# A change to a kernel

A Trainium2 kernel in raw Bass. Each change is traced through the code before it is run; then its result is given, and at the end why.

## The inputs

From the reference program:

~~~python
D_MODEL = 1024
BATCH = 1
SEQ = 256
DEPTH = 1
RET_HEADS = 4
RET_QK_DIM = 128
RET_V_DIM = 256
RET_CHUNK = 128
RET_QK_W = RET_HEADS * RET_QK_DIM
RET_V_W = RET_HEADS * RET_V_DIM
NA_HEADS = 8
NA_HEAD_DIM = 64
NA_W = NA_HEADS * NA_HEAD_DIM
GRID_W = 64
NA_WIN_ROWS = 8
NA_WIN_COLS = 16
NA_Q_BLOCK_COLS = 16
NA_K_BLOCK_COLS = 32
NA_REL_ROWS = 2 * NA_WIN_ROWS - 1
NA_REL_COLS = 2 * NA_WIN_COLS - 1
D_FF = 2816
RMS_EPS = 1e-6
ROPE_BASE = 10000.0
NEG_INF = -1e30
MIX_SPLITS = (RET_QK_W, RET_QK_W, RET_V_W, RET_V_W, NA_W, NA_W, NA_W, D_MODEL, D_MODEL)
MIX_IN_W = sum(MIX_SPLITS)
DEPTH_2 = 2
N_MIXERS = 2
N_A = (DEPTH_2 + 1) // 2
N_B = DEPTH_2 // 2
WIDTH = 3 * D_MODEL // 2
LRU_HEADS = 12
LRU_BLOCK = WIDTH // LRU_HEADS
CONV_A = 4
CONV_B = 3
LRU_C = 8.0
NORM_EPS = 1e-6
_drawn_inputs = setup_inputs
def setup_inputs(seed=0):
    out = dict(first_inputs(seed))
    for name, value in second_inputs(seed + 1).items():
        if name != "x":
            out[name + "_2"] = value
    return out
def setup_inputs(seed=0):
    import zlib
    import numpy as np
    out = dict(_drawn_inputs(seed))
    spreads = {}
    factors = {'na_rel_bias': 8.0,
     'ffn2_post_norm': 3.031,
     'norm_g_2': 3.491,
     'a_conv_b_2': 3.123,
     'a_gate_b_2': 8.0,
     'final_g_2': 2.836}
    for name, (base, spread) in spreads.items():
        noise = np.random.default_rng([zlib.crc32(name.encode()), seed]).standard_normal(out[name].shape)
        drawn = base * np.exp(spread * noise) if base else spread * noise
        out[name] = __import__('jax').numpy.asarray(drawn.astype(out[name].dtype))
    for name, factor in factors.items():
        out[name] = (out[name] * factor).astype(out[name].dtype)
    return out
~~~

## The kernel

This version passes the check below. Parts that the changes do not touch are left out, as marked.

~~~python
from contextlib import ExitStack
import numpy as np
import concourse.bass as bass
from concourse import mybir
F32 = mybir.dt.float32
F32R = mybir.dt.float32r
ALU = mybir.AluOpType
ACT = mybir.ActivationFunctionType
P = 128
S = 256
T = S // P
DM = 1024
KD = DM // P
# ... lines 14 to 16 left out
RH, RQ, RV = 4, 128, 256
# ... lines 18 to 29 left out
UNIT = 512
GROUP = 4 * UNIT
RING = 6
# ... lines 33 to 57 left out
    for _g in range(_n):
        if _name in CHUNKS_BEFORE and _g >= STRAIGHT:
            RELEASE.append(("chunk", CHUNKS_BEFORE[_name] + _g - STRAIGHT + 1))
        elif _name == "a_in" and _g >= A_STRAIGHT:
            RELEASE.append(("pair", _g - A_STRAIGHT + 1))
        elif _name == "b_in" and _g >= B_STRAIGHT:
            RELEASE.append(("b_half", 2 * (_g - B_STRAIGHT + 1)))
        elif _name == "mix_in" and _g in (4, 6):
            RELEASE.append(("acc0", FIRST_ACC[_name] + _g // 2 + 1))
        elif _name.endswith("_in") and _g % 2 or _name.endswith("_out") and _g == _n - 1:
            if _name == "ret_out":
                RELEASE.append(("ret", T))
            else:
                RELEASE.append(("acc", FIRST_ACC[_name] + (_g // 2 if _name.endswith("_in") else 0) + 1))
        else:
            RELEASE.append(("used", 1 + sum(kind == "used" for kind, _ in RELEASE)))
NORMS = [(0, False, 0.0, None), (1, True, 0.5, "f1_out"), (2, True, 1.0, "mix_out"), (3, True, 0.5, "f2_out"),
         (4, False, 1.0, "a_out"), (5, False, 1.0, "b_out")]
NEXT_GROUP = [FIRST_GROUP[name] for name in ("f1_in", "mix_in", "f2_in", "a_in", "b_in")] + [NG]
class Chain:
    def __init__(self, engine, semaphore):
        self.engine, self.semaphore, self.base, self.n = engine, semaphore, 0, 0
    def __call__(self, instruction):
        instruction.then_inc(self.semaphore, 1)
        self.n += 1
        self.engine.wait_ge(self.semaphore, self.base + self.n)
def build(nc, first_in, weights, x_turned_in, x_in, gain0_in, gains, rot_in, colmask_in, dist_in, decay_in, lam_in, bias_in, gate_w_in,
          gate_b_in, conv_a_in, conv_ab_in, conv_b_in, out):
    with ExitStack() as ctx:
        base = nc.sbuf_base + (-nc.sbuf_base) % 32
        cursor = [base]
        def at(name, shape, dt, offset):
            return nc.alloc_sbuf_tensor_at(name, shape, dt, offset=offset)
        def sb(name, shape, dt=F32):
            size = 4 * int(np.prod(shape[1:]))
            size += -size % 32
            tensor = at(name, shape, dt, cursor[0])
            cursor[0] += size
            return tensor
        def sem(name):
            return ctx.enter_context(nc.semaphore(name))
        w_lo = at("w_lo", [P, RING, GROUP], F32R, cursor[0])
        raw = sb("raw", [P, RING, GROUP])
        w_hi = sb("w_hi", [P, RING, GROUP], F32R)
        xT = sb("xT", [P, KD, 2, S], F32R)
        xT_hi, xT_lo = xT[:, :, 0], xT[:, :, 1]
        x = sb("x", [P, T, DM])
        gains_at = cursor[0]
        gain_post = sb("gain_post", [P, DM])
        gain_pre = sb("gain_pre", [P, DM])
        ident = sb("ident", [P, P])
        gain0 = sb("gain0", [P, KD])
        rot = sb("rot", [P, T, 3, 64])
        colmask = sb("colmask", [P, 3, KB])
        conv_a = sb("conv_a", [P, CH, 4])
        conv_ab = sb("conv_ab", [P, CH])
        conv_b = sb("conv_b", [P, CH, 3])
        gate_b = sb("gate_b", [P, CH, 2])
        logit = sb("logit", [P, 2 * RH + CH])
        ls = [sb(f"ls{i}", [P, 2 * RH + CH]) for i in range(5)]
        lrate = sb("lrate", [P, CH])
        lrate_half = sb("lrate_half", [P, CH])
        eps1 = sb("eps1", [P, 1])
        eps4 = sb("eps4", [P, 1])
        zero = sb("zero", [P, 1])
        spare = sb("spare", [P, 1])
        sumsq = sb("sumsq", [P, 4])
        std = sb("std", [P, 4])
        rstd = sb("rstd", [P, 4])
        rstd0 = sb("rstd0", [P, T])
        half_sums = sb("half_sums", [P, 2])
        half_bias = sb("half_bias", [P, 1])
        ret_sumsq = sb("ret_sumsq", [P, T, RH])
        ret_std = sb("ret_std", [P, T, RH])
        ret_rstd = sb("ret_rstd", [P, T, RH])
        neg_max = sb("neg_max", [P, UNITS])
        prob_sum = sb("prob_sum", [P, UNITS])
        prob_rec = sb("prob_rec", [P, UNITS])
        area = cursor[0] + (base - cursor[0]) % 1024
        temp_at = nc.sbuf_usable_end - 4 * T * DM - 64
        temp_at = temp_at() if callable(temp_at) else temp_at
        temp_at -= temp_at % 32
        assert temp_at - area >= 67584, temp_at - area
        tmp = at("tmp", [P, T, DM], F32, temp_at)
        x_turned = at("x_turned", [P, KD // 2, 2, S], F32, temp_at)
        hT_hi = at("hT_hi", [P, FF // P, S], F32R, area)
        hT_lo = at("hT_lo", [P, FF // P, S], F32R, area + 22528)
        silu_g = at("silu_g", [P, T, 256], F32, area + 45056)
        prod = at("prod", [P, 2, T, 256], F32, area + 47104)
        gate_c = at("gate_c", [P, 2, S], F32, area + 51200)
        prod_c = at("prod_c", [P, 2, S], F32, area + 53248)
        warm = at("warm", [P, P + 256], F32, area + 63488)
        rstd0_diag = at("rstd0_diag", [P, T, P], F32, area + 65536)
        rstd0_row = at("rstd0_row", [P, S], F32, area + 66560)
        nqT = at("nqT", [P, UNITS, P], F32, area)
        nkT = at("nkT", [P, NH // 2, S], F32, area + 8192)
        nv = at("nv", [P, T, NH * ND], F32, area + 12288)
        yretT_hi = at("yretT_hi", [P, KD, S], F32R, area)
        yretT_lo = at("yretT_lo", [P, KD, S], F32R, area + 24576)
        rqT = at("rqT", [P, RH, S], F32, area + 16384)
        rkT = at("rkT", [P, RH, S], F32, area + 20480)
        m_ret = at("m_ret", [P, T, DM], F32, area + 16384)
        rv_hi = at("rv_hi", [P, T, RH * RV], F32R, area + 24576)
        rv_lo = at("rv_lo", [P, T, RH * RV], F32R, gains_at)
        ynaT_hi = at("ynaT_hi", [P, NH // 2, S], F32R, area + 12288)
        ynaT_lo = at("ynaT_lo", [P, NH // 2, S], F32R, temp_at + 4096)
        decay = at("decay", [P, RH, T, S], F32, area + 32768)
        decay_lo = at("decay_lo", [P, RH, T, S], F32R, area + 32768)
        decay_hi = [at(f"decay_hi{h}", [P, T, S], F32R, place)
                    for h, place in enumerate((area + 53248, area + 55296, area, area + 2048))]
        m_na = at("m_na", [P, T, DM], F32, area + 32768)
        nqk_part = at("nqk_part", [P, T, 2, S], F32, area + 40960)
        y_ret = at("y_ret", [P, T, RH * RV], F32, area + 40960)
        nv_b = [at(f"nv_b{b}", [P, NH * ND], F32, place)
                for b, place in enumerate((area + 49152, area + 51200, area + 64512, temp_at + 2048))]
        stage = at("stage", [P, T, 512], F32, area + 53248)
        rot_b = at("rot_b", [P, T, 512], F32, area + 57344)
        dist = at("dist", [P, 2, T, S], F32, temp_at + 4096)
# ... lines 176 to 178 left out
        prob = at("prob", [P, 2, P], F32, temp_at)
        probT = at("probT", [P, 2, P], F32, temp_at + 1024)
# ... lines 181 to 184 left out
        a_stage = [at("a_stage0", [P, T, 512], F32, area + 63488), at("a_stage1", [P, T, 512], F32, temp_at)]
        yg_0 = at("yg_0", [P, 4, 512], F32, temp_at)
# ... lines 187 to 197 left out
        acc = ctx.enter_context(nc.psum_tensor("acc", [P, T, 2, UNIT], F32))
        aux = ctx.enter_context(nc.psum_tensor("aux", [P, 4, UNIT], F32))
# ... lines 200 to 210 left out
        acc_free_act = [sem(f"acc_free_act{t}") for t in range(T)]
        acc_free_dve = [sem(f"acc_free_dve{t}") for t in range(T)]
        gate_ready = [sem(f"gate_ready{t}") for t in range(T)]
        gate_chunk_full = sem("gate_chunk_full")
        chunk_full = sem("chunk_full")
        gate_part = sem("gate_part")
        up_part = sem("up_part")
        gate_summed = sem("gate_summed")
        up_summed = sem("up_summed")
        silu_ready = sem("silu_ready")
        prod_ready = sem("prod_ready")
        chunk_hi = sem("chunk_hi")
        chunk_lo = sem("chunk_lo")
        bank_full = sem("bank_full")
        bank_hi = sem("bank_hi")
        bank_free = sem("bank_free")
        consts_in = sem("consts_in")
        x_landed = [sem(f"x_landed{t}") for t in range(T)]
        turned_landed = [sem(f"turned_landed{j}") for j in range(KD // 2)]
        unit_landed = [sem(f"unit_landed{j}") for j in range(2)]
        unit_hi, unit_lo = sem("unit_hi"), sem("unit_lo")
        first_hi, turned_hi = sem("first_hi"), sem("turned_hi")
        part_landed = [sem(f"part_landed{g}") for g in range(1, 3)]
        ones_set = sem("ones_set")
        ident_ready = sem("ident_ready")
        gain0_landed = sem("gain0_landed")
        gains_in = sem("gains_in")
        post_std = sem("post_std")
        pre_std = sem("pre_std")
        sqrt_loaded = sem("sqrt_loaded")
        x_ready = sem("x_ready")
        xn_ready = sem("xn_ready")
        act_step = sem("act_step")
        dve_step = sem("dve_step")
        pool_step = sem("pool_step")
        eps_set = sem("eps_set")
        ls_neg = sem("ls_neg")
        ls_exp = sem("ls_exp")
        decay_arg = sem("decay_arg")
        decay_done = sem("decay_done")
        rv_hi_done = sem("rv_hi_done")
        decay_hi_done, decay_lo_done = sem("decay_hi_done"), sem("decay_lo_done")
        dist_in_s = sem("dist_in_s")
        bias_in_s = [sem(f"bias_in{i}") for i in range(2)]
        bias_ready = sem("bias_ready")
        pad_set = sem("pad_set")
        rot_done = sem("rot_done")
        s_full = sem("s_full")
        s_reduced = sem("s_reduced")
        p_ready = sem("p_ready")
        pT_full = sem("pT_full")
# ... lines 262 to 290 left out
        b_summed = sem("b_summed")
        b_y_ready = sem("b_y_ready")
        half_full = sem("half_full")
        x_half_ready = sem("x_half_ready")
        x_scaled_ready = sem("x_scaled_ready")
        half_summed = sem("half_summed")
        half_bias_ready = sem("half_bias_ready")
        last_rstd = sem("last_rstd")
        last_out_act = sem("last_out_act")
        last_out_dve = sem("last_out_dve")
        stored = sem("stored")
        def wait_acc_free(pe, t, n):
            a = ACC_ORDER[:n].count("A")
            v = n - a
            if a:
                pe.wait_ge(acc_free_act[t], a)
            if v:
                pe.wait_ge(acc_free_dve[t], v)
        def act_frees(t, instruction):
            instruction.then_inc(acc_free_act[t], 1)
        def pair_bank(b):
            return acc[:, b % 4 // 2, b % 2]
        block = ctx.enter_context(nc.Block())
        @block.sync
        def _(sp):
            def load_turned(j):
                sp.dma_start(x_turned[:, j].rearrange("p k q -> p (k q)"), x_turned_in[j]).then_inc(turned_landed[j], 16)
            def spread_nv():
                for t in range(T):
                    sp.wait_ge(acc_free_act[t], ACC_ORDER[:FIRST_ACC["mix_in"] + 1].count("A"))
                for b in range(NB):
                    for r in range(GR):
                        first = r % 2 * GW + KEY0[b]
                        sp.dma_start(nv_b[b][r * KB:(r + 1) * KB, :], nv[first:first + KB, r // 2, :])\
                            .then_inc(nv_spread, 16)
            load_turned(0)
            for j in range(2):
                sp.dma_start(raw[:, 0, j * UNIT:(j + 1) * UNIT], first_in[j]).then_inc(unit_landed[j], 16)
            load_turned(1)
            sp.dma_start(raw[:, 0, 2 * UNIT:].rearrange("p (j n) -> p j n", j=2),
                         first_in[2:4].rearrange("j p n -> p j n")).then_inc(landed[0], 16)
            for j in range(2, KD // 2):
                load_turned(j)
            for g in range(1, 3):
                for half, done in enumerate((part_landed[g - 1], landed[g])):
                    part = slice(half * GROUP // 2, (half + 1) * GROUP // 2)
                    sp.dma_start(raw[:, g, part], weights[g - 1][:, part]).then_inc(done, 16)
            sp.dma_start(raw[:, 3, :], weights[2]).then_inc(landed[3], 16)
            for t in range(T):
                sp.dma_start(x[:, t], x_in[t * P:(t + 1) * P, :]).then_inc(x_landed[t], 16)
            for g in range(4, RING):
                sp.dma_start(raw[:, g, :], weights[g - 1]).then_inc(landed[g], 16)
            for g in range(RING, NG):
                kind, n = RELEASE[g - RING]
                sp.wait_ge({"used": group_used, "acc": acc_full[1], "acc0": acc_full[0], "ret": ret_acc_full, "pair": pair_full, "b_half": b_half_full,
                            "chunk": chunk_full}[kind], n)
                sp.dma_start(raw[:, g % RING, :], weights[g - 1]).then_inc(landed[g % RING], 16)
                if g - RING == FIRST_GROUP["mix_in"] + 1:
                    spread_nv()
            for h in range(2):
                sp.wait_ge(xn_ready, 2 * 2 * 5 + h + 1)
                part = slice(h * DM // 2, (h + 1) * DM // 2)
                sp.dma_start(out[0:P, part], tmp[:, 0, part]).then_inc(stored, 16)
            sp.wait_ge(last_out_dve, 1)
            sp.dma_start(out[P:2 * P, DM // 2:], tmp[:, 1, DM // 2:]).then_inc(stored, 16)
            sp.wait_ge(stored, 16 * 2 * T)
        @block.gpsimd
        def _(pool):
# ... lines 359 to 367 left out
            def load_gains(n, post, pre):
                if post is not None:
                    pool.dma_start(gain_post[:], gains[post:post + 1, :].partition_broadcast(P)).then_inc(gains_in, 16)
                pool.dma_start(gain_pre[:], gains[pre:pre + 1, :].partition_broadcast(P)).then_inc(gains_in, 16)
            pool.wait_ge(landed[3], 16)
            for dst, src in ((colmask, colmask_in), (conv_a, conv_a_in), (conv_ab, conv_ab_in),
                             (conv_b, conv_b_in), (gate_b, gate_b_in), (rot, rot_in)):
                pool.dma_start(dst[:], src).then_inc(consts_in, 16)
            pool.dma_start(logit[:, 0:2 * RH], decay_in.partition_broadcast(P)).then_inc(consts_in, 16)
            pool.dma_start(logit[:, 2 * RH:], lam_in).then_inc(consts_in, 16)
            pool.wait_ge(landed[5], 16)
            load_gains(1, 1, 2)
            def load_bias(s):
                if s >= 2:
                    pool.wait_ge(bias_ready, s - 1)
                pool.dma_start(bias_raw[:, s % 2], bias_in[s]).then_inc(bias_in_s[s % 2], 16)
# ... lines 384 to 386 left out
            pool.dma_start(dist[:], dist_in).then_inc(dist_in_s, 16)
# ... lines 388 to 391 left out
            def mask_bias(s):
# ... lines 393 to 397 left out
                g.tensor_tensor(bias_m[:, s % 2], bias_raw[:, s % 2],
                                colmask[:, KINDS[s % NB]].unsqueeze(1).to_broadcast([P, GR, KB]), ALU.add).then_inc(bias_ready, 1)
# ... lines 400 to 416 left out
            pool.dma_start(gate_w[:], gate_w_in).then_inc(gate_w_in_s, 16)
# ... lines 418 to 428 left out
        def _(act):
# ... lines 430 to 432 left out
            def round_group(g):
                act.wait_ge(landed[g % RING], 16 * (g // RING + 1))
                a.activation(w_hi[:, g % RING], raw[:, g % RING], ACT.Copy).then_inc(hi_done, 1)
# ... lines 436 to 439 left out
            def take_hi(stage_name, n, dst, bank, source=None, scale=1.0):
                act.wait_ge(bank_full, FIRST_FILL[stage_name] + n + 1)
                a.activation(dst, source if source is not None else aux[:, bank], ACT.Copy, scale=scale)\
                    .then_inc(bank_hi, 1)
            def norm(n, post, factor, stage_name):
# ... lines 445 to 461 left out
                def parts(t):
                    if n == 5:
                        return
                    for h in range(2):
                        take_hi(f"t{n}", 2 * t + h, xT_hi[:, 4 * h:4 * h + 4, t * P:(t + 1) * P], 2 * t + h,
# ... lines 467 to 481 left out
            loads = [0]
            def opening():
                def token_sums(t):
                    act.wait_ge(x_landed[t], 16)
                    step(a.activation(prod[:].rearrange("p a t n -> p (a t n)"), x[:, t], ACT.Square,
                                      accum_out=sumsq[:, 2 + t:3 + t]))
                    a.activation(std[:, 2 + t:3 + t], sumsq[:, 2 + t:3 + t], ACT.Sqrt, bias=eps1[:], scale=1.0 / DM)\
                        .then_inc(pre_std, 1)
                def x_hi(j):
                    act.wait_ge(turned_landed[j], 16)
                    for e in range(2):
                        k = 2 * j + e
                        a.activation(xT_hi[:, k, :], x_turned[:, j, e], ACT.Identity, scale=gain0[:, k:k + 1])\
                            .then_inc(turned_hi, 1)
                def round_unit(j):
                    act.wait_ge(unit_landed[j], 16)
                    part = slice(j * UNIT, (j + 1) * UNIT)
                    a.activation(w_hi[:, 0, part], raw[:, 0, part], ACT.Copy).then_inc(unit_hi, 1)
                def round_half(g, half):
                    part = slice(half * GROUP // 2, (half + 1) * GROUP // 2)
                    act.wait_ge(part_landed[g - 1] if g and half == 0 else landed[g], 16)
                    a.activation(w_hi[:, g, part], raw[:, g, part], ACT.Copy)\
                        .then_inc(hi_done if half else half_hi, 1)
                round_unit(0)
                round_unit(1)
                act.wait_ge(gain0_landed, 16)
                x_hi(1)
                round_half(0, 1)
                x_hi(2)
                x_hi(3)
                round_half(1, 0)
                round_half(1, 1)
                round_half(2, 0)
                round_half(2, 1)
                split[0] = 3
                round_to(4)
                for t in range(T):
                    token_sums(t)
            act.dma_start(gain0[:], gain0_in).then_inc(gain0_landed, 16)
            act.wait_ge(eps_set, 3)
            load_sqrt()
            opening()
            def swiglu(which, normed):
                st = f"{which}_in"
                g0, c0, f0 = FIRST_GROUP[st], FIRST_ACC[st], FIRST_FILL[st]
                prods0 = ACC_ORDER[:c0].count("V")
                def silu(j, par, t):
                    act.wait_ge(acc_full[t], c0 + 1 + j)
                    if not (isinstance(j, int) and j == 0 and prods0 == 0):
                        act.wait_ge(acc_free_dve[t], prods0 + j)
                    if prods0 == 0:
                        if isinstance(j, int) and j == 0:
                            act.wait_ge(rstd0_ready, T)
                        a.activation(silu_g[:, t], acc[:, t, par, 0:256], ACT.Silu, scale=rstd0[:, t:t + 1])\
                            .then_inc(gate_ready[t], 1)
                    else:
                        a.activation(silu_g[:, t], acc[:, t, par, 0:256], ACT.Silu).then_inc(gate_ready[t], 1)
                def hidden_hi(j, par):
                    act.wait_ge(bank_full, f0 + 1 + j)
                    dst = hT_hi[:, bass.ds(2 * j, 2), :] if not isinstance(j, int) else hT_hi[:, 2 * j:2 * j + 2, :]
                    a.activation(dst, aux[:, par].rearrange("p (c q) -> p c q", c=2), ACT.Copy).then_inc(bank_hi, 1)
                c_before = CHUNKS_BEFORE[st]
                def gate_second_part(n):
                    act.wait_ge(gate_chunk_full, c_before + n + 1)
                    if n >= 2:
# ... lines 547 to 614 left out
            for c in range(13):
                for t in range(T):
# ... lines 617 to 632 left out
                    elif c >= 9:
                        dst, col = (m_ret, c - 9) if c < 11 else (m_na, c - 11)
                        act_frees(t, a.activation(dst[:, t, col * 512:(col + 1) * 512], source, ACT.Tanh, scale=0.5))
# ... lines 636 to 660 left out
            for t in range(T):
                for h in range(2):
                    take_hi("merged", 2 * t + h, xT_hi[:, 4 * h:4 * h + 4, t * P:(t + 1) * P], 2 * t + h,
# ... lines 664 to 771 left out
            def b_hi(j, par):
                act.wait_ge(b_y_ready, 1 + j)
                dst = yT_hi[:, j, :] if isinstance(j, int) else yT_hi[:, bass.ds(j, 1), :].rearrange("p a q -> p (a q)")
                a.activation(dst, b_y[:, par], ACT.Copy).then_inc(bank_hi, 1)
# ... lines 776 to 824 left out
        def _(dve):
# ... lines 826 to 828 left out
            def low_group(g, slot):
                dve.wait_ge(hi_done, g + 1)
                v.tensor_tensor(w_lo[:, slot], raw[:, slot], w_hi[:, slot].bitcast(F32), ALU.subtract)\
# ... lines 832 to 836 left out
            def low_half(g, half):
                assert split[0] == g
# ... lines 839 to 843 left out
                i = v.tensor_tensor(w_lo[:, slot, part], raw[:, slot, part], w_hi[:, slot, part].bitcast(F32),
# ... lines 845 to 850 left out
            def take_lo(stage_name, q, dst, hi, source, scale=None):
                dve.wait_ge(bank_hi, FIRST_SPLIT[stage_name] + q + 1)
                if scale is None:
                    i = v.tensor_tensor(dst, source, hi.bitcast(F32), ALU.subtract)
                else:
                    i = v.scalar_tensor_tensor(dst, source, scale, hi.bitcast(F32), ALU.mult, ALU.subtract)
                i.then_inc(bank_free, 1)
            def norm(n, post, factor, stage_name):
                posts = {1: 0, 2: 1, 3: 2}
                after = NEXT_GROUP[n]
                for t in range(T):
# ... lines 862 to 885 left out
                        v.scalar_tensor_tensor(tmp[:, t, part], x[:, t, part], rstd[:, 2 + t:3 + t],
                                               gain_pre[:, part], ALU.mult, ALU.mult).then_inc(xn_ready, 1)
                    if n < 5:
                        for h in range(2):
                            cols = slice(t * P, (t + 1) * P)
                            take_lo(f"t{n}", 2 * t + h, xT_lo[:, 4 * h:4 * h + 4, cols],
                                    xT_hi[:, 4 * h:4 * h + 4, cols],
                                    aux[:, 2 * t + h].rearrange("p (c q) -> p c q", c=4))
                    if t == 0:
                        low_to(after + 3)
            def opening():
                def x_lo(j):
                    for e in range(2):
                        k = 2 * j + e
                        if j == 0:
                            dve.wait_ge(first_hi, 1)
                        else:
                            dve.wait_ge(turned_hi, k - 1)
                        i = v.scalar_tensor_tensor(xT_lo[:, k, :], x_turned[:, j, e], gain0[:, k:k + 1],
                                                   xT_hi[:, k, :].bitcast(F32), ALU.mult, ALU.subtract)
                    i.then_inc(xn_ready, 1)
                def low_unit(j):
                    dve.wait_ge(unit_hi, j + 1)
                    part = slice(j * UNIT, (j + 1) * UNIT)
                    v.tensor_tensor(w_lo[:, 0, part], raw[:, 0, part], w_hi[:, 0, part].bitcast(F32), ALU.subtract)\
                        .then_inc(unit_lo, 1)
                dve.wait_ge(gain0_landed, 16)
                dve.wait_ge(turned_landed[0], 16)
                v.tensor_tensor(xT_hi[:, 0:2, :], x_turned[:, 0], gain0[:, 0:2].unsqueeze(2).to_broadcast([P, 2, S]),
                                ALU.mult).then_inc(first_hi, 1)
                x_lo(0)
                low_unit(0)
                low_unit(1)
                x_lo(1)
                low_half(0, 1)
                x_lo(2)
                x_lo(3)
                low_half(1, 0)
                low_half(1, 1)
                low_half(2, 0)
                low_half(2, 1)
                low_to(4)
                for t in range(T):
                    dve.wait_ge(pre_std, t + 1)
                    v.reciprocal(rstd0[:, t:t + 1], std[:, 2 + t:3 + t]).then_inc(rstd0_ready, 1)
                dve.wait_ge(rstd0_ready, T)
                for t in range(T):
                    if t == 0:
                        dve.wait_ge(ident_ready, 1)
                    v.tensor_scalar(rstd0_diag[:, t], ident[:], rstd0[:, t:t + 1], None, ALU.mult)\
                        .then_inc(rstd0_diag_ready, 1)
            v.memset(warm[:], 1.0).then_inc(warm_set, 1)
# ... lines 938 to 1025 left out
            def copy_fill(name, n, copies):
                dve.wait_ge(bank_full, FIRST_FILL[name] + n + 1)
                for k, (dst, src) in enumerate(copies):
                    i = v.tensor_copy(dst, src)
# ... lines 1030 to 1032 left out
            def rotate(t, par, n):
                source = acc[:, t, par].rearrange("p (h s i) -> p h s i", h=RH, s=2)
                turned = rot_b[:, t].rearrange("p (h s i) -> p h s i", h=RH, s=2)
                v.tensor_tensor(stage[:, t].rearrange("p (a i) -> p a i", a=2 * RH),
                                acc[:, t, par].rearrange("p (a i) -> p a i", a=2 * RH),
                                rot[:, t, 0:1].to_broadcast([P, 2 * RH, 64]), ALU.mult)
                v.tensor_tensor(turned[:, :, 0], source[:, :, 1], rot[:, t, 2:3].to_broadcast([P, RH, 64]), ALU.mult)
                i = v.tensor_tensor(turned[:, :, 1], source[:, :, 0], rot[:, t, 1:2].to_broadcast([P, RH, 64]),
                                    ALU.mult)
                i.then_inc(acc_free_dve[t], 1)
            for c in range(13):
                for t in range(T):
# ... lines 1045 to 1103 left out
                    if slot in (6, 7, 10, 11):
                        name, dst = ("rq", rqT) if slot < 10 else ("rk", rkT)
                        copy_fill(name, t, [(dst[:, :, t * P:(t + 1) * P], heads_of(0))])
# ... lines 1107 to 1172 left out
            for t in range(T):
# ... lines 1174 to 1187 left out
                for h in range(2):
                    cols, chunks = slice(t * P, (t + 1) * P), slice(4 * h, 4 * h + 4)
                    take_lo("merged", 2 * t + h, xT_lo[:, chunks, cols], xT_hi[:, chunks, cols], heads_of(2 * t + h),
# ... lines 1191 to 1234 left out
            def both_parts(g):
                assert split[0] == g
                dve.wait_ge(landed[g % RING], 16 * (g // RING + 1))
                v.tensor_copy(w_hi[:, g % RING], raw[:, g % RING]).then_inc(hi_done, 1)
# ... lines 1239 to 1392 left out
        def _(pe):
            m = nc.tensor
            def product(dst, hi, lo, k, t, slot, unit, first, last):
                cols = slice(t * P, (t + 1) * P)
                w = slice(unit * UNIT, (unit + 1) * UNIT)
                m.matmul(dst, hi[:, k, cols], w_hi[:, slot, w], start=first, stop=False)
                m.matmul(dst, hi[:, k, cols], w_lo[:, slot, w], start=False, stop=False)
                return m.matmul(dst, lo[:, k, cols], w_hi[:, slot, w], start=False, stop=last)
# ... lines 1401 to 1403 left out
            def opening():
                def products(xT, w, g, t, units):
                    column, half = divmod(g, 2)
                    for unit in units:
                        k = 4 * half + unit
                        i = m.matmul(acc[:, t, column], xT[:, k, t * P:(t + 1) * P], w[:, g, unit * UNIT:(unit + 1) * UNIT],
                                     start=k == 0 and xT is xT_hi and w is w_hi,
                                     stop=k == KD - 1 and w is w_lo)
# ... lines 1412 to 1414 left out
                for j in range(2):
                    pe.wait_ge(unit_hi, j + 1)
                    pe.wait_ge(first_hi, 1)
                    for t in range(T):
                        products(xT_hi, w_hi, 0, t, (j,))
                    pe.wait_ge(xn_ready, 1)
                    for t in range(T):
                        products(xT_lo, w_hi, 0, t, (j,))
                for j in range(2):
                    pe.wait_ge(unit_lo, j + 1)
                    for t in range(T):
                        products(xT_hi, w_lo, 0, t, (j,))
                for g, units in ((0, (2, 3)), (1, (0, 1)), (1, (2, 3)), (2, (0, 1)), (2, (2, 3))):
# ... lines 1428 to 1434 left out
                    for t in range(T):
                        products(xT_hi, w_hi, g, t, units)
                    if g < 2:
                        pe.wait_ge(xn_ready, n + 1)
                    for t in range(T):
                        products(xT_lo, w_hi, g, t, units)
# ... lines 1441 to 1444 left out
                    for t in range(T):
                        i = products(xT_hi, w_lo, g, t, units)
# ... lines 1447 to 1451 left out
                for t in range(T):
                    for unit in range(4):
                        i = product(acc[:, t, 1], xT_hi, xT_lo, 4 + unit, t, 3, unit, False, unit == 3)
# ... lines 1455 to 1461 left out
            def column_tile(g, par, t, before_half=None):
                for half in range(2):
# ... lines 1464 to 1467 left out
                    for unit in range(4):
                        i = product(acc[:, t, par], xT_hi, xT_lo, 4 * half + unit, t, (g + half) % RING, unit,
# ... lines 1470 to 1541 left out
            def swiglu(which, n):
# ... lines 1543 to 1557 left out
                def chunk(c):
# ... lines 1559 to 1564 left out
                    for half in range(2):
                        dst = acc[:, c % 2, half]
                        for k in range(KD):
                            w = slice(2 * P * k + P * half, 2 * P * k + P * (half + 1))
                            m.matmul(dst, w_hi[:, slot, w], xT[:, k].rearrange("p a q -> p (a q)"),
                                     start=k == 0, stop=False)
                            i = m.matmul(dst[:, 0:S], w_lo[:, slot, w], xT[:, k, 0], start=False, stop=k == KD - 1)
# ... lines 1572 to 1595 left out
            def pair_group(c, t):
                g = g0 + 2 * c + t
                pe.wait_ge(lo_done, g + 1)
                for half in range(2):
                    dst = acc[:, t, half]
                    for k in range(KD):
                        w = slice(2 * P * k + P * half, 2 * P * k + P * (half + 1))
                        m.matmul(dst, w_hi[:, g % RING, w], xT[:, k].rearrange("p a q -> p (a q)"),
                                 start=k == 0, stop=False)
                        i = m.matmul(dst[:, 0:S], w_lo[:, g % RING, w], xT[:, k, 0], start=False, stop=k == KD - 1)
# ... lines 1606 to 1632 left out
            def extras(slot):
# ... lines 1634 to 1645 left out
                if 18 <= slot < 22:
# ... lines 1647 to 1653 left out
                    for t in range(T):
                        dst, q = aux[:, 0, t * RV:(t + 1) * RV], slice(t * P, (t + 1) * P)
                        for k in range(T):
                            m.matmul(dst, decay_hi[h][:, k, q], rv_hi[:, k, cols], start=k == 0, stop=False)
                            m.matmul(dst, decay_lo[:, h, k, q], rv_hi[:, k, cols], start=False, stop=False)
                            i = m.matmul(dst, decay_hi[h][:, k, q], rv_lo[:, k, cols], start=False, stop=k == T - 1)
# ... lines 1660 to 1701 left out
            for t in range(T):
                for n in range(4):
                    out_tile("ret_out", n, t, yretT_hi, yretT_lo, KD, aux_target, lambda t: (ret_acc_full, 1))
                    if t == 1 and n == 1:
                        merged_transposes(0)
            for t in range(T):
                wait_acc_free(pe, t, FIRST_ACC["mix_out"])
                for n in range(4):
                    pe.wait_ge(bank_free, FIRST_FILL["merged"] + 2 * t + n // 2 + 1)
                    out_tile("mix_out", n, t, xT_hi, xT_lo, KD, acc_target, lambda t: (acc_full[t], 1),
# ... lines 1712 to 1724 left out
                            col = (2 * (f % 2) + j) * P
                            i = m.transpose(aux[:, f % 2, j * S + t * P:j * S + (t + 1) * P],
                                            a_stage[c][:, t, col:col + P], ident[:])
                    i.then_inc(bank_full, 1)
            def lru_gates(ch):
                if ch < 8:
                    pe.wait_ge(bank_free, f0 + ch // 2 + 1)
                else:
                    pe.wait_ge(pair_taken, ch // 2 - 3)
                if ch >= 2:
                    pe.wait_ge(g_taken, ch - 1)
                if ch == 0:
                    pe.wait_ge(gate_w_in_s, 16)
                for k in range(2):
                    i = m.matmul(aux[:, 2 + ch % 2, k * S:(k + 1) * S], gate_w[:, ch, k], u[:, ch], start=True, stop=True)
                i.then_inc(g_full, 1)
            def pair_product(b, half):
                g = g0 + A_STRAIGHT + b
                if half == 0:
                    pe.wait_ge(lo_done, g + 1)
                    if b < 4:
                        pe.wait_ge(acc_free_act[b // 2], n_act + 1 + b % 2)
                    else:
                        pe.wait_ge(pair_taken, b - 3)
                dst, slot = pair_bank(b)[:, half * S:(half + 1) * S], g % RING
                for k in range(KD):
                    w = slice(2 * P * k + P * half, 2 * P * k + P * (half + 1))
                    m.matmul(dst, w_hi[:, slot, w], xT_hi[:, k, :], start=k == 0, stop=False)
                    m.matmul(dst, w_hi[:, slot, w], xT_lo[:, k, :], start=False, stop=False)
                    i = m.matmul(dst, w_lo[:, slot, w], xT_hi[:, k, :], start=False, stop=k == KD - 1)
                if half:
                    i.then_inc(pair_full, 1)
            first_columns(3, "a_in", lambda half: staged_transposes(0) if half else None)
            for b in range(A_PAIRS):
                for half in range(2):
                    if (b, half) == (1, 0):
                        staged_transposes(1)
                    first = {(1, 0): 0, (1, 1): 2, (2, 0): 4, (2, 1): 6, (3, 0): 8, (3, 1): 10}.get((b, half))
                    if first is not None:
                        lru_gates(first)
                        lru_gates(first + 1)
                    pair_product(b, half)
            pe.wait_ge(g_taken, CH)
            out_stage("a_out", yT_hi, yT_lo, CH, lambda n: pe.wait_ge(y_low, n + 1), lambda: None, 4,
                      free=lambda t: pe.wait_ge(pair_taken, 6 + 2 * t))
            g0, c0, f0 = FIRST_GROUP["b_in"], FIRST_ACC["b_in"], FIRST_FILL["b_in"]
            n_dve = ACC_ORDER[:c0].count("V")
            def b_transposes(j, par):
                for t in range(T):
                    pe.wait_ge(acc_free_dve[t], n_dve + 1 + j)
                if isinstance(j, int) and j < 2:
                    pe.wait_ge(bank_free, f0)
                else:
                    pe.wait_ge(b_y_ready, j - 1)
                for k in range(2):
# ... lines 1780 to 1783 left out
            def b_pair(n):
# ... lines 1785 to 1790 left out
                for half in range(2):
                    dst = acc[:, n % 2, half]
                    for k in range(KD):
                        w = slice(2 * P * k + P * half, 2 * P * k + P * (half + 1))
                        m.matmul(dst, w_hi[:, g % RING, w], xT[:, k].rearrange("p a q -> p (a q)"),
                                 start=k == 0, stop=False)
                        i = m.matmul(dst[:, 0:S], w_lo[:, g % RING, w], xT[:, k, 0], start=False, stop=k == KD - 1)
# ... lines 1798 to 1806 left out
def _stream(inputs):
    def columns(w, order):
        w = w.reshape(KD, P, -1)[:, :, order]
        w = w.reshape(2, 4, P, order.shape[0], UNIT).transpose(3, 0, 2, 1, 4)
        return w.reshape(-1, P, GROUP)
    def pairs(w, order):
        w = w.reshape(KD, P, -1)[:, :, order]
        return w.transpose(2, 1, 0, 3).reshape(-1, P, GROUP)
    def rows(w):
        return w.reshape(-1, 2, P, DM).transpose(0, 2, 1, 3).reshape(-1, P, GROUP)
    def blocks(parts, width, at):
        each = at[1] // width
        return np.array([[p * at[1] + b * width + i for p in parts for i in range(width)] for b in range(each)])
# ... lines 1820 to 1823 left out
    mix = np.array([np.arange(mix_starts[n] + 512 * c, mix_starts[n] + 512 * (c + 1))
                    for n, c in (("nv", 0), ("rq", 0), ("rk", 0), ("rv", 0), ("rv", 1),
                                 ("rg", 0), ("rg", 1), ("gr", 0), ("gr", 1), ("gn", 0), ("gn", 1))])
    nqk = np.arange(mix_starts["nq"], mix_starts["nv"]).reshape(4, 2 * P)
    a_cols = np.array([np.arange(W2 + 512 * c, W2 + 512 * (c + 1)) for c in range(2)])
    a_pairs = np.concatenate([np.arange(W2 + 1024, 2 * W2), np.arange(W2)]).reshape(A_PAIRS, 2 * P)
    b_cols = blocks((0, 1, 3, 2), P, (0, W2))[:B_STRAIGHT // 2]
    b_pairs = np.stack([blocks(parts, P, (0, W2)) for parts in ((1, 2), (3, 0))], axis=1)[B_STRAIGHT // 2:]
    b_pairs = b_pairs.reshape(B_PAIRS, 2 * P)
    a = {k: np.asarray(v) for k, v in inputs.items()}
    return np.concatenate([
# ... lines 1835 to 1839 left out
def _bias_windows(rel):
    rows = rel[:, REL_R // 2 - (GR - 1):REL_R // 2 + GR]
    padded = np.pad(rows, ((0, 0), (0, 0), (GW - 1 - REL_C // 2, GW - 1 - REL_C // 2)))
    p, b, e, r, c, key_r, key_c = np.ix_(range(NH // 2), range(NB), range(2), range(GR), range(QB), range(GR), range(KB))
    windows = padded[2 * p + e, key_r - r + GR - 1, np.array(KEY0)[b] + key_c - (b * QB + c) + GW - 1]
    return windows.reshape(UNITS, P, GR, KB)
def _by_chunk(v):
    v = np.asarray(v)
    return np.moveaxis(v.reshape(v.shape[:-1] + (CH, P)), (-1, -2), (0, 1))
def kernel(**inputs):
    import concourse.bacc as bacc
    from concourse.bass_utils import run_bass_kernel_spmd
    f = np.float32
    inv = (f(1.0) / (f(10000.0) ** np.linspace(0.0, 1.0, 64, dtype=f))).astype(f)
    angle = np.arange(S, dtype=f)[:, None] * inv[None, :]
    rot = np.stack([np.cos(angle), np.sin(angle), -np.sin(angle)], axis=1).astype(f)
    rot = rot.reshape(T, P, 3, 64).transpose(1, 0, 2, 3)
    block = np.array([KINDS.index(i) for i in range(3)])[None, :, None]
    col = block * QB + (np.arange(P) % QB)[:, None, None]
    start = np.clip(col - WIN // 2, 0, GW - WIN)
    key = np.array(KEY0)[block] + np.arange(KB)[None, None, :]
    colmask = np.where((key >= start) & (key < start + WIN), f(0), f(-BIG)).astype(f)
    diff = (np.arange(S)[None, :] - np.arange(S)[:, None]).astype(f)
    dist = np.stack([np.maximum(diff, 0), np.maximum(-diff, 0)]).reshape(2, T, P, S).transpose(2, 0, 1, 3)
    a = {k: np.asarray(v) for k, v in inputs.items()}
    stream = _stream(inputs)
    arrays = {
        "first_in": stream[0].reshape(P, 4, UNIT).transpose(1, 0, 2),
        "weights": stream[1:],
        "x_turned_in": a["x"][0].T.reshape(KD // 2, 2, P, S).transpose(0, 2, 1, 3).reshape(KD // 2, P, 2 * S),
        "x_in": a["x"][0],
        "gain0_in": a["ffn1_pre_norm"].reshape(KD, P).T,
        "gains": np.concatenate([a["ffn1_pre_norm"], a["ffn1_post_norm"], a["mix_pre_norm"], a["mix_post_norm"],
                                 a["ffn2_pre_norm"], a["ffn2_post_norm"], a["norm_g_2"], a["final_g_2"][None]]),
        "rot_in": rot,
        "colmask_in": colmask,
        "dist_in": dist,
        "decay_in": np.concatenate([a["ret_decay_fwd"], a["ret_decay_bwd"]], axis=1),
        "lam_in": _by_chunk(a["a_lambda_2"][0]),
        "bias_in": _bias_windows(a["na_rel_bias"][0]),
        "gate_w_in": a["a_gate_w_2"][0].reshape(CH, P, 2, P).transpose(1, 0, 2, 3),
        "gate_b_in": a["a_gate_b_2"][0].reshape(CH, 2, P).transpose(2, 0, 1),
        "conv_a_in": _by_chunk(a["a_conv_w_2"][0]),
        "conv_ab_in": _by_chunk(a["a_conv_b_2"][0]),
        "conv_b_in": _by_chunk(a["b_conv_w_2"][0]),
    }
    nc = bacc.Bacc("TRN2", target_bir_lowering=False, num_devices=1)
    args = {}
    for name, value in arrays.items():
        arrays[name] = np.ascontiguousarray(value)
        args[name] = nc.dram_tensor(name, arrays[name].shape, F32, kind="ExternalInput").ap()
    args["out"] = nc.dram_tensor("out", (S, DM), F32, kind="ExternalOutput").ap()
    build(nc, **args)
    result = run_bass_kernel_spmd(nc, [arrays], core_ids=[0])
    return np.asarray(result.results[0]["out"]).reshape(1, S, DM)
~~~

## The check

Each version is built for the chip and then run in the instruction-level simulator with its race detector on. The run must end, and the outputs must be finite and agree with the reference within bounds. A version can fail by a data race, a semaphore race, a deadlock, NaN or inf, wrong values, a read of memory that it has not written, or a refusal by the build. The simulator fills memory that was never written with NaN and refuses most reads of bytes that still belong to an earlier tile.

## Change 1, to the kernel above

~~~diff
--- before.py
+++ after.py
@@ -1747,11 +1747,11 @@
                     else:
                         pe.wait_ge(pair_taken, b - 3)
                 dst, slot = pair_bank(b)[:, half * S:(half + 1) * S], g % RING
+                twice = dst.unsqueeze(1).to_broadcast([P, 2, S])
                 for k in range(KD):
                     w = slice(2 * P * k + P * half, 2 * P * k + P * (half + 1))
-                    m.matmul(dst, w_hi[:, slot, w], xT_hi[:, k, :], start=k == 0, stop=False)
-                    m.matmul(dst, w_hi[:, slot, w], xT_lo[:, k, :], start=False, stop=False)
-                    i = m.matmul(dst, w_lo[:, slot, w], xT_hi[:, k, :], start=False, stop=k == KD - 1)
+                    m.matmul(dst, w_lo[:, slot, w], xT_hi[:, k, :], start=k == 0, stop=False)
+                    i = m.matmul(twice, w_hi[:, slot, w], xT[:, k], start=False, stop=k == KD - 1)
                 if half:
                     i.then_inc(pair_full, 1)
             first_columns(3, "a_in", lambda half: staged_transposes(0) if half else None)
~~~

### Trace

1. The diff has one hunk, in `pair_product(b, half)` of the `a_in` stage.
 - It adds `twice = dst.unsqueeze(1).to_broadcast([P, 2, S])`, a view of the same 256 PSUM columns with a step-0 dimension of count 2.
 - Three matmuls per k become two. `w_lo` times `xT_hi` goes first and carries `start=k == 0`; then `w_hi` times `xT[:, k]` goes into `twice`, with `stop` on the last k.
 - `i`, which carries `pair_full`, is now the doubled matmul. No wait and no buffer changes.

2. Shapes. `xT` is `[P, KD, 2, S]`, so `xT[:, k]` is `[128, 2, 256]`: 512 moving columns, the stated maximum. `twice` is also `[128, 2, 256]`. The stationary `w_hi[:, slot, w]` is 128 by 128. For k=7, half=1, `w` is 1920 to 2048, inside GROUP = 2048. Each element is addressed inside one bank: half 0 covers columns 0 to 255, half 1 covers 256 to 511. Size and range close.

3. Are the operands ready? `pe.wait_ge(lo_done, g + 1)` stands at half 0, ahead of both halves, so moving the `w_lo` read to the front is covered by it. The low part follows the high part, through `dve.wait_ge(hi_done, g + 1)` in `low_group`. The old code also read both `xT_hi` and `xT_lo` here for all k, so `xT[:, k]` names no new bytes. Both views alias one tensor with one dtype, F32R. This closes.

4. Bank ownership. At b=0, `pair_bank(0)` is `acc[:, 0, 0]` and waits for `acc_free_act[0]`. At b=3 it is `acc[:, 1, 1]`, waiting for `acc_free_act[1]`. At b=4 it returns to `acc[:, 0, 0]` after `pair_taken` 1. The waits are unchanged. `pair_full` rises once per b, on the last matmul of half 1; matmuls complete in program order, so it covers both halves and the weight slot reads that `("pair", ...)` releases. No semaphore fault follows.

5. Written bits, with b=0, half=0. At k=0 the `w_lo` matmul has `start=True`: it clears the bank's bits, overwrites columns 0 to 255 and sets their bits. The doubled matmul therefore meets set bits at every column it names. At half=1 the start clears the bits of columns 0 to 255 again but keeps their data, and that group is finished. The order of the two products is right for accumulation, and no seed is lost.

6. What does the doubled matmul leave? Column j receives output j (`w_hi` by `xT_hi`) and output 256+j (`w_hi` by `xT_lo`) from one instruction. The sum needed is old + H + L. If the accumulation is performed element after element, both are added. If the instruction reads its destination once and writes results afterwards, the second repeat replaces the first and column j holds old + L. The Trainium skill's PSUM page describes flags 0x0 as adding the current output element where the bit is set, a per-element wording; it does not say what one matmul does when its pattern names an element twice. The DMA page warns that repeated destinations lose additions, but that is another engine.

7. Size of the effect under the second reading. H is the principal product of every k; L and the `w_lo` product are only rounding remainders. After eight k the column would hold only remainders, for all `A_PAIRS` pairs. Those values are finite, feed the recurrent branch and gates, and reach the output through `a_out`. The error would be far above a rounding difference.

8. Does other printed code support repeated accumulation? `pair_group`, `b_pair` and `chunk` send the same 512-wide `xT[:, k]` product to a full 512-column `dst`, with distinct columns per half, leaving the two parts to be added elsewhere. No printed line writes a PSUM element twice in one instruction, so nothing printed closes the question of step 6. Existing `to_broadcast` views are inputs, where a repeat is harmless.

9. Could the build object? The output stays in one bank with unit inner step and partitions from dimension 0. No cited rule forbids a step of 0 in a matmul output, though none grants it. A refusal stays possible but unsupported.

10. Weighing. Waits, ranges, written bits and bank sharing all hold. The one open access is the step-0 output of `m.matmul(twice, ...)`. Element-by-element accumulation would give the exact sum; a vector-wise read and write would drop the main product. No race, hang or unwritten read precedes it. The forecast leans to lost additions, finite but wrong values; a pass through sequential accumulation is the main alternative, and a build refusal comes third.

Verdict before the run: it gives wrong values (chance of passing: 42 in 100).

### Result

The version was refused by the build.

~~~text
AssertionError: Matmult output 0 (acc): the access pattern [[2048, 128], [0, 2], [1, 256]] ([step, count] pairs, steps in elements) names some elements more than once. No semaphore wait can go between two writes of one instruction, and bass does not define which of them stays (an accumulating DMA loses additions). Name each element once, or split the instruction into several, each waiting for the one before to complete.
  line 1892, in kernel: build(nc, **args)
  line 1392, in build: @block.tensor
  line 1766, in _: pair_product(b, half)
  line 1754, in pair_product: i = m.matmul(twice, w_hi[:, slot, w], xT[:, k], start=False, stop=k == KD - 1)
~~~

## Why change 1 failed

Another version passed the same check. Against the failing version (the hunks that bear on the fault; 10 others are left out):

~~~diff
--- before.py
+++ after.py
@@ -1747,11 +1745,11 @@
                     else:
                         pe.wait_ge(pair_taken, b - 3)
                 dst, slot = pair_bank(b)[:, half * S:(half + 1) * S], g % RING
-                twice = dst.unsqueeze(1).to_broadcast([P, 2, S])
                 for k in range(KD):
                     w = slice(2 * P * k + P * half, 2 * P * k + P * (half + 1))
-                    m.matmul(dst, w_lo[:, slot, w], xT_hi[:, k, :], start=k == 0, stop=False)
-                    i = m.matmul(twice, w_hi[:, slot, w], xT[:, k], start=False, stop=k == KD - 1)
+                    m.matmul(dst, w_hi[:, slot, w], xT_hi[:, k, :], start=k == 0, stop=False)
+                    m.matmul(dst, w_hi[:, slot, w], xT_lo[:, k, :], start=False, stop=False)
+                    i = m.matmul(dst, w_lo[:, slot, w], xT_hi[:, k, :], start=False, stop=k == KD - 1)
                 if half:
                     i.then_inc(pair_full, 1)
             first_columns(3, "a_in", lambda half: staged_transposes(0) if half else None)
~~~

The cause is `twice = dst.unsqueeze(1).to_broadcast([P, 2, S])`, used as the output of `m.matmul(twice, w_hi[:, slot, w], xT[:, k], ...)`. One partition row of `acc` holds T * 2 * UNIT = 2 * 2 * 512 = 2048 elements. The view therefore becomes `[[2048, 128], [0, 2], [1, 256]]`: 512 elements written per partition onto 256 distinct ones, each named twice. The builder checks the output pattern as the instruction is made and raises the assertion at that call, before any simulation.

The deciding rule is in the message: an instruction must name each output element once, because no semaphore wait can go between two writes of one instruction and bass does not define which stays. The skill's DMA page has a like rule for a DMA destination. Its PSUM page describes accumulation where the bit is set, but gives no rule for a matmul output that repeats an element.

The hunk shown removes `twice` and restores three matmuls per k, each writing the plain `dst` of 256 distinct columns. The `xT_hi` and `xT_lo` products by `w_hi` become separate accumulating instructions. This cures the pattern itself rather than silencing the check, since the sum no longer depends on a repeated element within one instruction.

On a chip. The build refuses this version, so no program exists and nothing reaches a chip.

The trace in hindsight. Step 9 went wrong. It found the step-0 output and then left the refusal "possible but unsupported", because "No cited rule forbids a step of 0 in a matmul output". The assumption was that a builder with no quoted rule would accept it. Step 10 then ranked the refusal third, behind two guesses about how repeated accumulation would run.

The facts were already in steps 1, 2, 6 and 8: count 2 with step 0, 256 addresses for 512 results, and no printed instruction that writes an element twice. Step 6 cited the DMA page's warning that "repeated destinations lose additions", but set it aside as "another engine". Its reason, that no wait fits between two writes of one instruction, applies to any instruction. A refusal comes before any value exists, so it should have been weighed first.

Steps 6 and 7 argue about finite values that were not run; the lost main product is unproven. The waits, banks and ranges in steps 2 to 4 recount correctly. No second fault was named.

To carry over. When a change puts a broadcast view, a step of 0 with a count above 1, in the output position of a matmul, count the distinct elements against the elements written. If an element is named twice, expect the builder to refuse it, even where the instruction accumulates.
